# A change to a kernel

A Trainium2 kernel in raw Bass. Each change is traced through the code before it is run; then its result is given, and at the end why.

## The inputs

From the reference program:

~~~python
D_MODEL = 1024
BATCH = 1
SEQ = 512
DEPTH = 2
GRID_W = 64
HEAD_DIM = 64
QBLK = 128
EPS = 1e-6
NEG_INF = -1e30
ROPE_THETA = 10000.0
A_HEADS = 4
A_WIN_R = 8
A_WIN_C = 16
A_COL_BLK = 16
A_KEY_COLS = 32
B_HEADS = 4
B_KV_HEADS = 2
B_WINDOW = 128
T5_BUCKETS = 32
T5_MAX_DIST = 128
C_HEADS = 4
C_KV_HEADS = 2
D_HEADS = 4
D_Q_LORA = 256
D_KV_LORA = 128
D_NOPE = 64
D_ROPE = 32
D_V = 64
N_BRANCH = 4
BRANCH_W = 256
D_FF = ((8 * D_MODEL + 3 * 256 - 1) // (3 * 256)) * 256
A_W = A_HEADS * HEAD_DIM
B_QW = B_HEADS * HEAD_DIM
B_KVW = B_KV_HEADS * HEAD_DIM
C_QW = C_HEADS * HEAD_DIM
C_KVW = C_KV_HEADS * HEAD_DIM
IN_SPLITS = (A_W, A_W, A_W, B_QW, B_KVW, B_KVW, C_QW, C_KVW, C_KVW,
             D_Q_LORA, D_KV_LORA, D_ROPE, N_BRANCH * D_MODEL)
IN_WIDTH = sum(IN_SPLITS)
kernel_name = 'hybrid_gated_encoder_block'
_drawn_inputs = setup_inputs
def setup_inputs(seed: int = 0) -> dict:
    key = jax.random.key(seed)
    ks = jax.random.split(key, 20)
    f32 = jnp.float32
    def nrm(k, shape, scale):
        return jax.random.normal(k, shape, f32) * scale
    def gain(k, shape):
        return 1.0 + 0.05 * jax.random.normal(k, shape, f32)
    return {
        'x': nrm(ks[0], (BATCH, SEQ, D_MODEL), 1.0),
        'w_in': nrm(ks[1], (DEPTH, D_MODEL, IN_WIDTH), D_MODEL ** -0.5),
        'a_rpb': nrm(ks[2], (DEPTH, A_HEADS, 2 * A_WIN_R - 1, 2 * A_WIN_C - 1), 0.5),
        'b_sink': nrm(ks[3], (DEPTH, B_HEADS), 1.0),
        't5_bias': nrm(ks[4], (T5_BUCKETS, B_HEADS), 0.5),
        'c_q_norm': gain(ks[5], (DEPTH, HEAD_DIM)),
        'c_k_norm': gain(ks[6], (DEPTH, HEAD_DIM)),
        'd_q_norm': gain(ks[7], (DEPTH, D_Q_LORA)),
        'd_kv_norm': gain(ks[8], (DEPTH, D_KV_LORA)),
        'd_w_q_up': nrm(ks[9], (DEPTH, D_Q_LORA, D_HEADS * (D_NOPE + D_ROPE)), D_Q_LORA ** -0.5),
        'd_w_kv_up': nrm(ks[10], (DEPTH, D_KV_LORA, D_HEADS * (D_NOPE + D_V)), D_KV_LORA ** -0.5),
        'w_branch': nrm(ks[11], (DEPTH, N_BRANCH, BRANCH_W, D_MODEL), BRANCH_W ** -0.5),
        'w_out': nrm(ks[12], (DEPTH, D_MODEL, D_MODEL), D_MODEL ** -0.5),
        'ln_pre_mix': gain(ks[13], (DEPTH, D_MODEL)),
        'ln_post_mix': gain(ks[14], (DEPTH, D_MODEL)),
        'ln_pre_ffn': gain(ks[15], (DEPTH, D_MODEL)),
        'ln_post_ffn': gain(ks[16], (DEPTH, D_MODEL)),
        'ffn_w_gu': nrm(ks[17], (DEPTH, D_MODEL, 2 * D_FF), D_MODEL ** -0.5),
        'ffn_w_down': nrm(ks[18], (DEPTH, D_FF, D_MODEL), D_FF ** -0.5),
    }
def setup_inputs(seed=0):
    import zlib
    import numpy as np
    out = dict(_drawn_inputs(seed))
    spreads = {}
    factors = {'b_sink': 8.0, 'c_q_norm': 3.47, 'c_k_norm': 3.959, 'd_q_norm': 2.903}
    for name, (base, spread) in spreads.items():
        noise = np.random.default_rng([zlib.crc32(name.encode()), seed]).standard_normal(out[name].shape)
        drawn = base * np.exp(spread * noise) if base else spread * noise
        out[name] = __import__('jax').numpy.asarray(drawn.astype(out[name].dtype))
    for name, factor in factors.items():
        out[name] = (out[name] * factor).astype(out[name].dtype)
    return out
~~~

## The kernel

This version passes the check below. Parts that the changes do not touch are left out, as marked.

~~~python
from contextlib import ExitStack
import numpy as np
import concourse.bass as bass
from concourse import mybir
ALU = mybir.AluOpType
ACT = mybir.ActivationFunctionType
AX = mybir.AxisListType
F32 = mybir.dt.float32
F32R = mybir.dt.float32r
I32 = mybir.dt.int32
P = 128
DM = 1024
KD = DM // P
S = 512
NT = S // P
L = 2
HD = 64
# ... lines 18 to 23 left out
ROPE_THETA = 10000.0
BR = "DABC"
W_IN_AT = dict(Aq=0, Ak=256, Av=512, Bq=768, Bkv=1024, Cq=1280, Ckv=1536, Dlat=1792, gates=2208)
N_LAT = W_IN_AT["gates"] - W_IN_AT["Dlat"]
PIECES = []
for _b in BR:
    PIECES += dict(D=[("Dlat0", 4 * N_LAT), ("Dlat1", 4 * N_LAT), ("gateD0", 2048), ("Dup", 1280)], A=[("Aq", 2048), ("Ak", 2048), ("Av", 2048)],
                   B=[("Bq", 2048), ("Bkv", 2048)], C=[("Cq", 2048), ("Ckv", 2048)])[_b]
    PIECES += [(f"gate{_b}{j}", 2048) for j in range(_b == "D", 4)] + [(f"branch{_b}", 2048)]
N_FIRST = len(PIECES)
N_OUT, N_GU, N_DOWN = 4, KF, 2 * KD
OUT0 = N_FIRST
GU0 = OUT0 + N_OUT
DOWN0 = GU0 + N_GU
PIECES += [(f"out{j}", 2048) for j in range(N_OUT)] + [(f"gu{j}", 2048) for j in range(N_GU)]
PIECES += [(f"down{d}{h}", 1408) for d in range(KD) for h in range(2)]
NP_ = len(PIECES)
PIECE = {name: n for n, (name, _) in enumerate(PIECES)}
KH = KF // 2
GATE0 = {b: 16 * i for i, b in enumerate(BR)}
Y0 = {b: 16 * i + 8 for i, b in enumerate(BR)}
WOUT0 = 64
GUM0 = WOUT0 + KD
DOWNM0 = GUM0 + 2 * KF
N_MAIN = DOWNM0 + KD
WORK = []
for _b in BR:
    WORK += dict(D=["Dlat0", "Dlat1", "Dlat2"] + [f"Dq{t}" for t in range(NT)] + [f"Dkv{t}" for t in range(NT)],
                 A=["Aq0", "Aq1", "Ak0", "Ak1", "Av0", "Av1"], B=["Bq0", "Bq1", "Bk", "Bv"],
                 C=["Cq0", "Cq1", "Ckv0", "Ckv1"])[_b]
    WORK += [("score", _b, h, t) for h in range(4) for t in range(NT)]
WORK_AT = {n: i for i, n in enumerate(WORK)}
N_WORK = len(WORK)
TURN = [("stat", "pre_mix"), ("spread", "pre_mix")]
for _b in BR:
    TURN += dict(D=[("latent", c) for c in range(3)] + [(x, h) for h in range(4) for x in ("Dq", "Dk")],
                 B=["Bv0", "Bv1"], C=[("C", c) for c in range(3)]).get(_b, [])
    TURN += [("prob", _b, h, k) for h in range(4) for k in range(NT)]
for _n in ("post_mix", "pre_ffn", "post_ffn"):
    TURN += [("stat", _n), ("spread", _n)]
TURN_AT = {n: i for i, n in enumerate(TURN)}
N_TURN = len(TURN)
MIX_DVE, FFN_DVE = 3, 5
N_X = MIX_DVE + KD
X0 = KD - FFN_DVE
NORMS = ["pre_mix", "post_mix", "pre_ffn", "post_ffn"]
SPLIT = [("h", "pre_mix", d) for d in range(KD)]
for _b in BR:
    SPLIT += dict(D=[("latent", c) for c in range(3)] + [("V", "D", t) for t in range(NT)]
                  + [(x, h) for h in range(4) for x in ("Dq", "Dk")],
                  A=["Aq0", "Aq1", "Ak0", "Ak1"] + [("V", "A", t) for t in range(NT)],
                  B=["Bq0", "Bq1", "Bk"] + [("V", "B", t) for t in range(NT)],
                  C=[("V", "C", t) for t in range(NT)] + [("C", c) for c in range(3)])[_b]
    for _h in range(4):
        SPLIT += [("prob", _b, _h, k) for k in range(NT)]
        SPLIT += [("o", _b, _h // 2)] if _h % 2 else []
SPLIT += [("merged", d) for d in range(KD)] + [("h", "pre_ffn", d) for d in range(KD)]
ACT0 = len(SPLIT)
SPLIT += [("act", j) for j in range(KF)]
SPLIT_AT = {n: i for i, n in enumerate(SPLIT)}
N_SPLIT = len(SPLIT)
COPY = [f"Dlat{t}" for t in range(NT)] + [f"Dq{t}" for t in range(NT)] + [f"Dk{t}" for t in range(NT)] + ["Cq0", "Cq1", "Ckv0", "Ckv1"]
COPY_AT = {n: i for i, n in enumerate(COPY)}
# ... lines 87 to 97 stand in the diff
    assert points[-1] == 8 * STEPS
    return points
GATE_POINTS = {b: gate_points(b) for b in BR}
def gate_point(b, h, n):
    return len(GATE_BEFORE[b]) + 9 * h + n
def gates_after(b, t):
    return (t,) if banded(b) else range(NT) if t == NT - 1 else ()
def gate_tiles(b, point):
    before = GATE_POINTS[b][point - 1] if point else 0
    return range(before // STEPS, GATE_POINTS[b][point] // STEPS)
def banded(b):
    return b in "AB"
def window(b, t):
    return range(max(0, t - 1), min(NT, t + 2)) if banded(b) else range(NT)
PARAMS = {}
_at = 0
for _n, _w in (("pre_mix", 8), ("post_mix", 8), ("pre_ffn", 8), ("post_ffn", 8), ("latent", 3), ("sink", 4), ("cq", 64), ("ck", 64)):
    PARAMS[_n] = (_at, _at + _w)
    _at += _w
N_PARAM = _at
CONST = {}
_at = 0
for _n, _w in (("ident", P), ("mean", 1), ("cosC", NT * 32), ("sinC", NT * 32), ("cosD", NT * 16), ("sinD", NT * 16),
               ("maskA", 3 * 48)):
    CONST[_n] = (_at, _at + _w)
    _at += _w
N_CONST = _at
BIAS_X = 512
RPB_ROW = 64
RPB_HEAD = 15 * RPB_ROW
N_RPB = 4 * RPB_HEAD + RPB_ROW
N_CHAIN = 256
def at(l, per_layer, n):
    return l * per_layer + n
def view(ap, dims):
    return bass.AP(tensor=ap.tensor, offset=ap.offset, ap=[list(ap.ap[0])] + [list(d) for d in dims])
def program(nc, stream, x_in, const_in, params_in, rpb_in, t5_in, hot_in, out):
    stream = stream.rearrange("l n p c -> (l n) p c")
    rpb_line = nc.dram_tensor("rpb_line", (16, N_RPB), F32).ap()
    t5_first = nc.dram_tensor("t5_first", (4, BIAS_X), F32).ap()
    t5_line = nc.dram_tensor("t5_line", (P, 4 * BIAS_X), F32).ap()
    base = (nc.sbuf_base + 31) // 32 * 32
    def sb(name, shape, dt, offset):
        size = 4 * int(np.prod(shape[1:]))
        assert base + offset + size <= nc.sbuf_usable_end, (name, base + offset + size)
        return nc.alloc_sbuf_tensor_at(name, shape, dt, offset=base + offset)
    K = 1024
    x = sb("x", [P, KD, S], F32, 0)
    h_hi = sb("h_hi", [P, KD, S], F32R, 16 * K)
    h_lo = sb("h_lo", [P, KD, S], F32R, 32 * K)
    raw = sb("raw", [P, 2, 2048], F32, 48 * K)
    w_hi = sb("w_hi", [P, 2, 2048], F32R, 64 * K)
    w_lo = sb("w_lo", [P, 2, 2048], F32R, 80 * K)
    Z = 96 * K
    gates = sb("gates", [P, KD, S], F32, Z)
    merged = sb("merged", [P, KD, S], F32, Z + 16 * K)
    o_hi = sb("o_hi", [P, 2, S], F32R, Z + 32 * K)
    o_lo = sb("o_lo", [P, 2, S], F32R, Z + 36 * K)
    prob = sb("prob", [P, NT, S], F32, Z + 40 * K)
    pt_hi = sb("pt_hi", [P, 2, S], F32R, Z + 48 * K)
    pt_lo = sb("pt_lo", [P, 2, S], F32R, Z + 52 * K)
    yt = sb("yt", [P, 2, S], F32, Z + 52 * K)
# ... lines 160 to 181 left out
    V = Z + 88 * K
# ... lines 183 to 193 left out
    def scratch(name, offset):
        return dict(sq=sb(f"sq_{name}", [P, 2, S], F32, offset), sum=sb(f"sum_{name}", [P, S], F32, offset + 4 * K))
    norm_z, norm_h = scratch("z", Z + 16 * K), scratch("h", 32 * K)
    norm_f = dict(sq=sb("sq_f", [P, KD, S], F32, Z + 40 * K), sum=sb("sum_f", [P, S], F32, Z + 56 * K))
    scratch_of = dict(pre_mix=norm_f, post_mix=norm_z, pre_ffn=norm_f, post_ffn=norm_h)
    kept_h = sb("kept_h", [P, KD, S], F32, 16 * K)
    kept_of = dict(post_mix=gates, post_ffn=kept_h)
# ... lines 201 to 208 left out
    r_token = tiny[:, 72:76]
# ... lines 210 to 213 left out
    with ExitStack() as ctx:
# ... lines 215 to 219 left out
        work = [psum(f"work{i}") for i in range(3)]
        turn = [psum(f"turn{i}") for i in range(2)]
        pv = psum("pv")
        ffn_bank = [main, work[:2]]
# ... lines 224 to 276 left out
        def value_place(part, b, t):
            place = part[:, t, :, :].rearrange("p a (c d) -> p a c d", d=HD)[:, :, 0:3:2, :]
# ... lines 279 to 305 left out
        def _(pool):
# ... lines 307 to 317 left out
            ends = dict(Dup=(work_done, "Dkv3"),
                        Aq=(work_done, "Aq1"), Ak=(work_done, "Ak1"), Av=(work_done, "Av1"), Bq=(work_done, "Bq1"),
                        Bkv=(work_done, "Bv"), Cq=(work_done, "Cq1"), Ckv=(work_done, "Ckv1"))
            def free_after(l, n):
# ... lines 322 to 326 left out
                if name in ends:
                    return work_done, at(l, N_WORK, WORK_AT[ends[name][1]] + 1)
# ... lines 329 to 352 left out
        def _(pe):
            pe.sem_inc(main_done, 1)
            pe.wait_ge(t5_loaded, 32)
            pe.matmul(work[0][0:4, :], t5[:, :], hot[:, :], start=True, stop=True).then_inc(t5_mm, 1)
# ... lines 357 to 375 left out
            def wait_work(l, w):
# ... lines 377 to 385 left out
                elif n[:3] == "Ckv":
                    wait_split(l, ("V", "C", 2 * int(n[3]) + 1))
                elif n in COPY:
                    pe.wait_ge(copied, at(l, N_COPY, COPY_AT[n] + 1))
                elif n[:3] == "Dkv":
                    wait_split(l, ("V", "D", int(n[3])))
                elif n[:2] == "Av":
                    wait_split(l, ("V", "A", 2 * int(n[2]) + 1))
                else:
                    wait_split(l, n)
            def wait_turn(l, t):
# ... lines 397 to 408 left out
                elif n in ("Bv0", "Bv1"):
                    wait_split(l, ("V", "B", 2 * int(n[2]) + 1))
# ... lines 411 to 431 left out
            def spread(l, name):
# ... lines 433 to 435 left out
                for tt in range(NT):
                    mm = pe.matmul(turn[t % 2][:, P * tt:P * tt + P], view(r_out[:, tt:], [[0, P]]), ident, start=True, stop=True)
# ... lines 438 to 454 left out
            def by_feature(l, name, n, col, width):
                w = WORK_AT[name]
                wait_work(l, w)
                for k in range(KD):
                    a = width * k + col
                    mm = three(work[w % 3][:, :], w_hi[:, n % 2, a:a + P], w_lo[:, n % 2, a:a + P],
                               h_hi[:, k, :], h_lo[:, k, :], k == 0, k == KD - 1)
                mm.then_inc(work_done, 1)
            def by_token(l, name, n, tiles, col, cols, width):
                w = WORK_AT[name]
                wait_work(l, w)
                for i, t in enumerate(tiles):
                    dst = work[w % 3][:, i * cols:(i + 1) * cols]
# ... lines 468 to 478 left out
            def queries(b, h):
                if b == "D":
                    return qd_hi[0:DQK, h, :], qd_lo[0:DQK, h, :]
                a = HD * (h % 2)
                return qa_hi[a:a + HD, h // 2, :], qa_lo[a:a + HD, h // 2, :]
            def keys(b, h):
                if b == "D":
                    return kd_hi[0:DQK, h, :], kd_lo[0:DQK, h, :]
                a, j = HD * (h % 2), h // 2 if b == "A" else 0
                return ka_hi[a:a + HD, j, :], ka_lo[a:a + HD, j, :]
            def head(l, b, h):
                (q_h, q_l), (k_h, k_l) = queries(b, h), keys(b, h)
                for t in range(NT):
                    w = WORK_AT[("score", b, h, t)]
# ... lines 493 to 495 left out
                    three(work[w % 3][:, 0:n], q_h[:, P * t:P * t + P], q_l[:, P * t:P * t + P],
# ... lines 497 to 507 left out
                def values(k):
# ... lines 509 to 513 left out
                    v = slice(HD * (h % 2), HD * (h % 2) + P)
# ... lines 515 to 547 left out
            with pe.Fori(0, L) as l:
                for t in range(3):
                    wait_work(l, WORK_AT[f"Dlat{t}"])
                for k in range(KD):
# ... lines 552 to 555 left out
                    for t in range(NT):
                        mm = three((work[t] if t < 3 else pv)[:, 0:N_LAT],
# ... lines 558 to 564 left out
                gate_steps(l, "D", 0)
                spread(l, "pre_mix")
                gate_steps(l, "D", 1)
# ... lines 568 to 570 left out
                gate_steps(l, "D", 2)
                n = PIECE["Dup"]
                wait_piece(l, n)
                for t in range(NT):
                    w = WORK_AT[f"Dq{t}"]
                    wait_work(l, w)
                    for j in range(2):
                        if t == 0:
                            wait_split(l, ("latent", j))
                        mm = three(work[w % 3][:, 0:384], lat_hi[:, j, P * t:P * t + P], lat_lo[:, j, P * t:P * t + P],
# ... lines 581 to 583 left out
                for t in range(NT):
                    w = WORK_AT[f"Dkv{t}"]
                    wait_work(l, w)
                    three(work[w % 3][:, :], lat_hi[:, 2, P * t:P * t + P], lat_lo[:, 2, P * t:P * t + P],
                          w_hi[:, n % 2, 768:1280], w_lo[:, n % 2, 768:1280], True, True).then_inc(work_done, 1)
                gate_steps(l, "D", 3)
                pe.wait_ge(copied, at(l, N_COPY, COPY_AT["Dk3"] + 1))
                for h in range(4):
                    for i, (name, tm, count) in enumerate((("Dq", dq_tm, 4), ("Dk", dk_tm, 3))):
                        pe.wait_ge(latents, at(l, 4, count))
                        turn_tiles(l, (name, h), [tm[:, t, DQK * h:DQK * h + DQK] for t in range(NT)], DQK)
                        gate_steps(l, "D", 4 + 2 * h + i)
                for h in range(4):
                    wait_split(l, ("Dk", h))
                    head(l, "D", h)
                branch_out(l, "D")
# ... lines 600 to 606 left out
                for h in range(4):
                    if h == 0:
                        wait_split(l, "Ak1")
                    head(l, "A", h)
                branch_out(l, "A")
# ... lines 612 to 620 left out
                for h in range(4):
                    if h == 0:
                        wait_split(l, "Bk")
                    head(l, "B", h)
                branch_out(l, "B")
# ... lines 626 to 628 left out
                wait_piece(l, PIECE["Ckv"])
                by_token(l, "Ckv0", PIECE["Ckv"], (0, 1), 0, 256, 256)
                by_token(l, "Ckv1", PIECE["Ckv"], (2, 3), 0, 256, 256)
                gate_steps(l, "C", 0)
                for j in range(3):
                    pe.wait_ge(c_ready, at(l, 2, 1 + j // 2))
                    turn_tiles(l, ("C", j), [c_tm[:, t, P * j:P * j + P] for t in range(NT)])
                    gate_steps(l, "C", 1 + j)
                for h in range(4):
                    if h == 0:
                        wait_split(l, ("C", 2))
                    head(l, "C", h)
                branch_out(l, "C")
# ... lines 642 to 700 left out
        def _(act):
# ... lines 702 to 707 left out
            def wait_work_done(l, name):
                act.wait_ge(work_done, at(l, N_WORK, WORK_AT[name] + 1))
# ... lines 710 to 737 left out
            def gate_tanh(l, b, point):
                for j in gate_tiles(b, point):
                    act.wait_ge(gate_scaled, at(l, 4 * KD, KD * BR.index(b) + j + 1))
                    act.activation(gates[:, j, :], gates[:, j, :], ACT.Tanh, scale=0.5).then_inc(tanh_done, 1)
            def value_parts(l, b, t, src, scale=1.0):
                hi(l, ("V", b, t), value_place(v_hi, b, t), src, scale)
            def head(l, b, h):
                q0 = 16 * BR.index(b) + 4 * h
                for t in range(NT):
                    w = WORK_AT[("score", b, h, t)]
                    n = P * len(window(b, t))
                    src = prob[:, t, 0:n] if banded(b) else work[w % 3][:, 0:n]
                    act.wait_ge(max_done, at(l, 64, q0 + t + 1))
                    e = act.activation(prob[:, t, 0:n], src, ACT.Exp, bias=negmax[:, t:t + 1], accum_out=sums[:, t:t + 1])
                    if b == "B":
                        e = act.activation(esink[:, t:t + 1], param("sink", h), ACT.Exp, bias=negmax[:, t:t + 1])
                    e.then_inc(exp_done, 1)
                    for n in gates_after(b, t):
                        gate_tanh(l, b, gate_point(b, h, n))
                for k in range(NT):
# ... lines 758 to 761 left out
                    gate_tanh(l, b, gate_point(b, h, 4 + k))
                if h % 2:
                    act.wait_ge(pv_done, at(l, 9, 1 + 2 * BR.index(b) + h // 2 + 1))
                    dst, src = o_hi[:, h // 2, :], pv[:, :]
                    if b == "B":
                        dst, src = in_blocks(dst), in_sequence(src)
                    hi(l, ("o", b, h // 2), dst, src)
                gate_tanh(l, b, gate_point(b, h, 8))
# ... lines 770 to 775 left out
            with act.Fori(0, L) as l:
# ... lines 777 to 786 left out
                banks = work + [pv]
                for t in range(NT):
                    r = r_token[:, t:t + 1]
# ... lines 790 to 792 left out
                for t in range(NT):
                    assert next(copies) == f"Dlat{t}"
                    act.activation(d_tm[:, t, :], banks[t][:, 0:N_LAT], ACT.Copy, scale=r_token[:, t:t + 1]).then_inc(copied, 1)
                act.wait_ge(t5_sem, 16 * l + 32)
                act.dma_start(bias_b[:, :, :], bass.AP(tensor=t5_line.tensor, offset=P - 1,
                                                       ap=[[4 * BIAS_X - 1, P], [BIAS_X, 4], [1, 384]])).then_inc(t5_ready, 16)
                gate_tanh(l, "D", 0)
                for j in range(3):
                    wait_turn_done(l, ("latent", j))
                    hi(l, ("latent", j), lat_hi[:, j, :], turn[TURN_AT[("latent", j)] % 2][:, :], param("latent", j))
                gate_tanh(l, "D", 1)
                gate_tanh(l, "D", 2)
                for t in range(NT):
                    wait_work_done(l, f"Dq{t}")
                    copy(l, f"Dq{t}", dq_tm[:, t, :], work[WORK_AT[f"Dq{t}"] % 3][:, 0:384])
                act.wait_ge(v_clear, at(l, 2, 2))
                for t in range(NT):
                    wait_work_done(l, f"Dkv{t}")
                    kv = work[WORK_AT[f"Dkv{t}"] % 3][:, :].rearrange("p (h c) -> p h c", h=4)
                    copy(l, f"Dk{t}", dk_tm[:, t, :].rearrange("p (h c) -> p h c", h=4)[:, :, 0:HD], kv[:, :, 0:HD])
                    value_parts(l, "D", t, view(kv[:, :, HD:P], [[2 * P, 2], [P, 2], [1, HD]]))
                gate_tanh(l, "D", 3)
                for h in range(4):
                    wait_turn_done(l, ("Dq", h))
                    hi(l, ("Dq", h), qd_hi[0:DQK, h, :], turn[TURN_AT[("Dq", h)] % 2][0:DQK, :], DQK ** -0.5)
                    wait_turn_done(l, ("Dk", h))
                    hi(l, ("Dk", h), kd_hi[0:DQK, h, :], turn[TURN_AT[("Dk", h)] % 2][0:DQK, :])
                for h in range(4):
                    head(l, "D", h)
                for name, dst, scale in (("Aq", qa_hi, HD ** -0.5), ("Ak", ka_hi, 1.0)):
                    for j in range(2):
                        n = FEATURE.index(f"{name}{j}")
                        act.wait_ge(feature_done, at(l, len(FEATURE), n + 1))
                        hi(l, f"{name}{j}", dst[:, j, :], feature[:, n, :], scale)
                        if n == 0:
                            act.wait_ge(rpb_sem, 16 * l + 16)
                            for r in range(ROWS):
                                act.dma_start(rpb[16 * r:16 * r + 16, :, :],
                                              bass.AP(tensor=rpb_line.tensor, offset=(7 - r) * RPB_ROW + 15,
                                                      ap=[[N_RPB - 1, 16], [RPB_HEAD, 4], [1, 512]])).then_inc(rpb_in_place, 16)
                for j in range(2):
                    wait_work_done(l, f"Av{j}")
                    for i in range(2):
                        src = work[WORK_AT[f"Av{j}"] % 3][:, 256 * i:256 * i + 256].rearrange("p (a c d) -> p a c d", a=2, c=2)
                        value_parts(l, "A", 2 * j + i, src, r_token[:, 2 * j + i:2 * j + i + 1])
                for h in range(4):
                    head(l, "A", h)
                for j, (name, dst, scale) in enumerate((("Bq0", qa_hi[:, 0, :], HD ** -0.5), ("Bq1", qa_hi[:, 1, :], HD ** -0.5),
                                                        ("Bk", ka_hi[:, 0, :], 1.0))):
                    act.wait_ge(feature_done, at(l, len(FEATURE), FEATURE.index(name) + 1))
                    hi(l, name, dst, feature[:, j, :], scale)
                for t in range(NT):
                    wait_turn_done(l, f"Bv{t // 2}")
                    src = turn[TURN_AT[f"Bv{t // 2}"] % 2][:, P * (t % 2):P * (t % 2) + P]
                    value_parts(l, "B", t, src.rearrange("p (c d) -> p c d", d=HD))
                for h in range(4):
                    head(l, "B", h)
                def copy_tiles(name, cols, at_col):
                    wait_work_done(l, name)
                    assert next(copies) == name
                    for t in (2 * int(name[-1]), 2 * int(name[-1]) + 1):
                        e = act.activation(c_tm[:, t, at_col:at_col + cols], work[WORK_AT[name] % 3][:, 256 * (t % 2):256 * (t % 2) + cols],
                                           ACT.Copy, scale=r_token[:, t:t + 1])
                    e.then_inc(copied, 1)
                copy_tiles("Cq0", 256, 0)
                copy_tiles("Cq1", 256, 0)
                for j in range(2):
                    copy_tiles(f"Ckv{j}", P, 256)
# ... lines 861 to 867 stand in the diff
                    if j < 2:
# ... lines 869 to 876 stand in the diff
                    act.wait_ge(merged_done, at(l, 3 * KD, 2 * KD + d + 1))
                    hi(l, ("merged", d), h_hi[:, d, :], merged[:, d, :], 0.5)
                keep(l, "post_mix")
                ffn_input(l)
                with act.Fori(0, KF // 2) as i:
                    for s in range(2):
                        act.wait_ge(ffn_scaled, l * KF + 2 * i + s + 3)
                        act.activation(ffn_t[:, s, :], ffn_g[:, s, :], ACT.Tanh, scale=0.5).then_inc(ffn_tanh, 1)
                        act.wait_ge(ffn_full, l * KF + 2 * i + s + 1)
                        act.sem_inc(waited, 1)
                        act.activation(act_hi[:, bass.ds(2 * i + s, 1), :].rearrange("p a s -> p (a s)"), ffn_g[:, s, :],
                                       ACT.Copy).then_inc(hi_done, 1)
                keep(l, "post_ffn")
        @block.vector
        def _(dve):
            dve.sem_inc(ffn_scaled, 2)
            dve.sem_inc(ffn_up, 2)
            dve.wait_ge(t5_mm, 1)
            dve.tensor_copy(t5_row[:, :], work[0][0:4, :]).then_inc(t5_copied, 1)
            dve.sem_inc(x_dve, X0)
            for d in range(KD):
                dve.wait_ge(x_loaded[d // 2], 16)
                dve.sem_inc(x_dve, 1)
            dve.wait_ge(loaded, 16)
            steps = [0]
            def step(l, ins):
                ins.then_inc(chain, 1)
                steps[0] += 1
                dve.wait_ge(chain, at(l, N_CHAIN, steps[0]))
            splits = iter(SPLIT)
            def lo(l, name, dst, src, part, scale=None, after=None):
                assert next(splits) == name
                dve.wait_ge(hi_done, at(l, N_SPLIT, SPLIT_AT[after or name] + 1))
                if scale is None:
                    dve.tensor_tensor(dst, src, part.bitcast(F32), ALU.subtract).then_inc(lo_done, 1)
                else:
                    dve.scalar_tensor_tensor(out=dst, in0=src, scalar=scale, in1=part.bitcast(F32),
                                             op0=ALU.mult, op1=ALU.subtract).then_inc(lo_done, 1)
            def feature_tile(l, name, in_order=False):
                n = FEATURE.index(name)
                dve.wait_ge(work_done, at(l, N_WORK, WORK_AT[name] + 1))
                dst, src, factors = feature[:, n % 4, :], work[WORK_AT[name] % 3][:, :], r_all[:, :]
                if in_order:
                    dst, src, factors = in_sequence(dst), in_blocks(src), in_blocks(factors)
                dve.tensor_tensor(dst, src, factors, ALU.mult).then_inc(feature_done, 1)
            def gate_scale(l, b, point):
                for j in gate_tiles(b, point):
                    if j == 0 and b != BR[0]:
                        dve.wait_ge(y_used, at(l, 4 * KD, KD * BR.index(b)))
                    m = GATE0[b] + j
                    dve.wait_ge(main_done, at(l, N_MAIN, m + 2))
                    dve.tensor_tensor(gates[:, j, :], main[m % 2][:, :], r_all[:, :], ALU.mult).then_inc(gate_scaled, 1)
            def root(l, n, last=None):
                v, y, t = r_in[:, 0:n], r_out[:, 0:n], r_tmp[:, 0:n]
                step(l, dve.tensor_scalar(y.bitcast(I32), v.bitcast(I32), -0.5, float(0x5F3759DF), ALU.mult, ALU.add))
                for i in range(3):
                    step(l, dve.tensor_tensor(t, y, y, ALU.mult))
                    step(l, dve.scalar_tensor_tensor(out=t, in0=t, scalar=-0.5, in1=v, op0=ALU.mult, op1=ALU.mult))
                    e = dve.scalar_tensor_tensor(out=y, in0=t, scalar=1.5, in1=y, op0=ALU.add, op1=ALU.mult)
                    if i == 2 and last is not None:
                        e.then_inc(last, 1)
                    else:
                        step(l, e)
            def sum_squares(l, name, tiles):
                base = dict(pre_mix=0, post_mix=KD, pre_ffn=2 * KD - 1, post_ffn=3 * KD - 1)[name]
# ... lines 942 to 961 left out
            def mixer_input(l):
# ... lines 963 to 965 left out
                token_factor(l, "pre_mix", r_token)
# ... lines 967 to 978 left out
            def wait_work_done(l, name):
                dve.wait_ge(work_done, at(l, N_WORK, WORK_AT[name] + 1))
            def value_parts(l, b, t, src, scale=None):
                last = t if b == "D" else t | 1
                lo(l, ("V", b, t), value_place(v_lo, b, t), src, value_place(v_hi, b, t), scale, after=("V", b, last))
            def norm_and_rotate(l, g0, n, gain):
                x = c_tm[:, :, HD * g0:HD * (g0 + n)]
                heads = x.rearrange("p t (g d) -> p t g d", d=HD)
                squares = c_sq[:, 0:NT * HD * n]
                step(l, dve.tensor_tensor(squares.rearrange("p (t d) -> p t d", t=NT), x, x, ALU.mult))
                step(l, dve.tensor_reduce(r_in[:, 0:NT * n], squares.rearrange("p (g d) -> p g d", d=HD), AX.X, ALU.add))
                step(l, dve.tensor_scalar(r_in[:, 0:NT * n], r_in[:, 0:NT * n], 1.0 / HD, EPS, ALU.mult, ALU.add))
                root(l, NT * n)
                step(l, dve.tensor_tensor(heads, heads, view(r_out, [[n, NT], [1, n], [0, HD]]), ALU.mult))
                step(l, dve.tensor_tensor(heads, heads, view(param(gain, 0, HD), [[0, NT], [0, n], [1, HD]]), ALU.mult))
# ... lines 994 to 1004 left out
            def window_bias(l, h):
                a, blocks = 0, ((1, 2), (0, 3), (0, 2))
                for v, (b0, nb) in enumerate(blocks):
                    src = view(rpb[:, h, 16 * b0:], [[16, nb], [RPB_ROW, ROWS], [1, 16]])
                    mask = view(c("maskA")[:, 48 * v + 16 * b0:], [[16, nb], [0, ROWS], [1, 16]])
# ... lines 1010 to 1012 left out
            def head(l, b, h):
                q0, w0 = 16 * BR.index(b) + 4 * h, WORK_AT[("score", b, h, 0)]
                def maximum(t):
                    n = P * len(window(b, t))
                    scores = work[(w0 + t) % 3][:, 0:n]
# ... lines 1018 to 1021 left out
                    if b == "A":
# ... lines 1023 to 1032 left out
                def normalise(t):
                    n = P * len(window(b, t))
                    dve.wait_ge(exp_done, at(l, 64, q0 + t + 1))
                    if b == "B":
# ... lines 1037 to 1040 left out
                for t in range(NT):
                    maximum(t)
                    if t:
                        normalise(t - 1)
                    if t == NT - 1:
                        normalise(t)
                    for n in gates_after(b, t):
                        gate_scale(l, b, gate_point(b, h, n))
                for k in range(NT):
                    qs = [q for q in range(NT) if k in window(b, q)]
                    a, z = P * qs[0], P * (qs[-1] + 1)
                    lo(l, ("prob", b, h, k), pt_lo[:, k % 2, a:z], turn[TURN_AT[("prob", b, h, k)] % 2][:, a:z], pt_hi[:, k % 2, a:z])
                    gate_scale(l, b, gate_point(b, h, 4 + k))
                if h % 2:
                    j = h // 2
                    dst, src, part = o_lo[:, j, :], pv[:, :], o_hi[:, j, :]
                    if b == "B":
                        dst, src, part = in_blocks(dst), in_sequence(src), in_blocks(part)
                    lo(l, ("o", b, j), dst, src, part)
                gate_scale(l, b, gate_point(b, h, 8))
            def gate_outputs(l, b):
                def merged_lo(d):
                    lo(l, ("merged", d), h_lo[:, d, :], merged[:, d, :], h_hi[:, d, :], 0.5)
                for d in range(KD):
                    m = Y0[b] + d
                    dve.wait_ge(main_done, at(l, N_MAIN, m + 2))
                    dve.wait_ge(tanh_done, at(l, 4 * KD, KD * BR.index(b) + d + 1))
                    dst = merged[:, d, :] if b == BR[0] else yt[:, d % 2, :]
                    if b != BR[0] and d >= 2:
                        dve.wait_ge(merged_done, at(l, 3 * KD, KD * (BR.index(b) - 1) + d - 1))
                    dve.scalar_tensor_tensor(out=dst, in0=gates[:, d, :], scalar=1.0, in1=main[m % 2][:, :],
                                             op0=ALU.add, op1=ALU.mult).then_inc(y_used, 1)
                    if b != BR[0]:
                        dve.wait_ge(y_used, at(l, 4 * KD, KD * BR.index(b) + d + 1))
                        dve.tensor_tensor(merged[:, d, :], merged[:, d, :], yt[:, d % 2, :], ALU.add).then_inc(merged_done, 1)
                    if b == BR[-1] and d >= KD - 2:
                        merged_lo(d - (KD - 2))
                for d in range(2, KD) if b == BR[-1] else ():
                    merged_lo(d)
            with dve.Fori(0, L) as l:
                dve.wait_ge(params_in_place, 16 * l + 16)
                mixer_input(l)
                for part in (v_hi, v_lo):
                    dve.memset(part[:, :, :, HD:2 * HD].rearrange("p a b c -> p (a b) c").bitcast(F32), 0.0).then_inc(v_clear, 1)
                gate_scale(l, "D", 0)
                dve.wait_ge(lat_squared, at(l, 1, 1))
                dve.tensor_scalar(r_in[:, 0:NT], r_in[:, 0:NT], 1.0 / QL, EPS, ALU.mult, ALU.add)
                step(l, dve.tensor_scalar(r_in[:, NT:2 * NT], r_in[:, NT:2 * NT], 1.0 / KVL, EPS, ALU.mult, ALU.add))
                root(l, 2 * NT)
                dve.wait_ge(copied, at(l, N_COPY, COPY_AT["Dlat3"] + 1))
                for i, (lo_c, hi_c) in enumerate(((0, QL), (QL, QL + KVL))):
                    dve.tensor_tensor(d_tm[:, :, lo_c:hi_c], d_tm[:, :, lo_c:hi_c],
                                      view(r_out[:, NT * i:], [[1, NT], [0, hi_c - lo_c]]), ALU.mult).then_inc(latents, 1)
                cos, sin = (c(n).rearrange("p (t c) -> p t c", t=NT) for n in ("cosD", "sinD"))
                k1, k2 = d_tm[:, :, 384:400], d_tm[:, :, 400:416]
                kr = [rope_d[:, i, 0:64].rearrange("p (t c) -> p t c", t=NT) for i in range(4)]
                for i, (a1, a2) in enumerate(((k1, cos), (k2, sin), (k2, cos), (k1, sin))):
                    e = dve.tensor_tensor(kr[i], a1, a2, ALU.mult)
                step(l, e)
                k_out = dk_tm[:, :, :].rearrange("p t (h c) -> p t h c", h=4)
                wide = [view(rope_d[:, i, 0:64], [[16, NT], [0, 4], [1, 16]]) for i in range(4)]
                dve.tensor_tensor(k_out[:, :, :, 64:80], wide[0], wide[1], ALU.subtract)
                dve.tensor_tensor(k_out[:, :, :, 80:96], wide[2], wide[3], ALU.add).then_inc(latents, 1)
                for j in range(3):
# ... lines 1105 to 1110 stand in the diff
                wcos, wsin = (view(c(n), [[16, NT], [0, 4], [1, 16]]) for n in ("cosD", "sinD"))
                qr = [rope_d[:, i, :].rearrange("p (t h c) -> p t h c", t=NT, h=4) for i in range(4)]
                for i, (a1, a2) in enumerate(((q1, wcos), (q2, wsin), (q2, wcos), (q1, wsin))):
                    e = dve.tensor_tensor(qr[i], a1, a2, ALU.mult)
# ... lines 1115 to 1123 stand in the diff
                    lo(l, ("Dk", h), kd_lo[0:DQK, h, :], turn[TURN_AT[("Dk", h)] % 2][0:DQK, :], kd_hi[0:DQK, h, :])
                for h in range(4):
                    head(l, "D", h)
                gate_outputs(l, "D")
                for n, (dst, part, scale) in enumerate(((qa_lo[:, 0, :], qa_hi[:, 0, :], HD ** -0.5), (qa_lo[:, 1, :], qa_hi[:, 1, :], HD ** -0.5),
                                                        (ka_lo[:, 0, :], ka_hi[:, 0, :], None), (ka_lo[:, 1, :], ka_hi[:, 1, :], None))):
                    feature_tile(l, FEATURE[n])
                    lo(l, FEATURE[n], dst, feature[:, n, :], part, scale)
                dve.wait_ge(rpb_in_place, 128 * l + 128)
                window_bias(l, 0)
                for t in range(NT):
                    assert next(splits) == ("V", "A", t)
                    dve.wait_ge(hi_done, at(l, N_SPLIT, SPLIT_AT[("V", "A", t | 1)] + 1))
                    for a in range(2):
                        src = work[WORK_AT[f"Av{t // 2}"] % 3][:, 256 * (t % 2) + P * a:256 * (t % 2) + P * a + P]
                        e = dve.scalar_tensor_tensor(out=value_place(v_lo, "A", t)[:, a], in0=src.rearrange("p (c d) -> p c d", d=HD),
                                                     scalar=r_token[:, t:t + 1], in1=value_place(v_hi, "A", t)[:, a].bitcast(F32),
                                                     op0=ALU.mult, op1=ALU.subtract)
                    e.then_inc(lo_done, 1)
                for h in range(4):
                    if h:
                        window_bias(l, h)
                    head(l, "A", h)
                gate_outputs(l, "A")
                dve.wait_ge(t5_ready, 16 * l + 16)
                for n, (dst, part, scale) in enumerate(((qa_lo[:, 0, :], qa_hi[:, 0, :], HD ** -0.5), (qa_lo[:, 1, :], qa_hi[:, 1, :], HD ** -0.5),
                                                        (ka_lo[:, 0, :], ka_hi[:, 0, :], None))):
                    feature_tile(l, FEATURE[4 + n], True)
                    lo(l, FEATURE[4 + n], dst, feature[:, n, :], part, scale)
                feature_tile(l, "Bv", True)
                for t in range(NT):
                    value_parts(l, "B", t, turn[TURN_AT[f"Bv{t // 2}"] % 2][:, P * (t % 2):P * (t % 2) + P].rearrange("p (c d) -> p c d", d=HD))
                for h in range(4):
                    head(l, "B", h)
# ... lines 1158 to 1178 stand in the diff
                output_factor(l, "post_mix")
                for d in range(KD + 2):
                    if d < KD:
                        add_output(l, "post_mix", d, d, d < MIX_DVE)
                    if d >= 2:
                        lo(l, ("h", "pre_ffn", d - 2), h_lo[:, d - 2, :], x[:, d - 2, :], h_hi[:, d - 2, :], param("pre_ffn", d - 2))
                sum_squares(l, "pre_ffn", KD)
                token_factor(l, "pre_ffn")
                step(l, dve.tensor_copy(r_ffn[:, :], factor("pre_ffn")))
                dve.sem_inc(waited, 1)
                with dve.Fori(0, KF // 2) as i:
                    for s in range(2):
                        n = l * KF + 2 * i + s
                        gate_bank, up_bank = ffn_bank[s]
                        dve.wait_ge(main_done, l * N_MAIN + 4 * i + (GUM0 + 2 * s + 2))
                        dve.wait_ge(lo_done, l * N_SPLIT + 2 * i + (ACT0 + s - 1))
                        dve.tensor_tensor(ffn_g[:, s, :], gate_bank[:, :], r_ffn[:, :], ALU.mult).then_inc(ffn_scaled, 1)
                        dve.wait_ge(ffn_tanh, n + 1)
                        dve.scalar_tensor_tensor(out=ffn_g[:, s, :], in0=ffn_t[:, s, :], scalar=1.0, in1=ffn_g[:, s, :],
                                                 op0=ALU.add, op1=ALU.mult).then_inc(ffn_gate, 1)
                        dve.wait_ge(ffn_gate, n + 1)
                        dve.wait_ge(main_done, l * N_MAIN + 4 * i + (GUM0 + 2 * s + 3))
                        dve.tensor_tensor(ffn_t[:, s, :], up_bank[:, :], r_ffn[:, :], ALU.mult).then_inc(ffn_up, 1)
                        dve.wait_ge(ffn_up, n + 3)
                        dve.scalar_tensor_tensor(out=ffn_g[:, s, :], in0=ffn_g[:, s, :], scalar=0.5, in1=ffn_t[:, s, :],
                                                 op0=ALU.mult, op1=ALU.mult).then_inc(ffn_full, 1)
                        dve.wait_ge(hi_done, l * N_SPLIT + 2 * i + (ACT0 + s + 1))
                        j = bass.ds(2 * i + s, 1)
                        dve.tensor_tensor(act_lo[:, j, :].rearrange("p a s -> p (a s)"), ffn_g[:, s, :],
                                          act_hi[:, j, :].rearrange("p a s -> p (a s)").bitcast(F32), ALU.subtract).then_inc(lo_done, 1)
                output_factor(l, "post_ffn")
                for i, d in enumerate([*range(FFN_DVE, KD), *range(FFN_DVE)]):
                    add_output(l, "post_ffn", d, i, d < FFN_DVE)
                dve.wait_ge(x_dve, at(l, N_X, N_X + MIX_DVE + FFN_DVE))
                dve.sem_inc(x_dve, X0)
                dve.sem_inc(chain, N_CHAIN - steps[0])
def weight_stream(w_in, w_q, w_kv, w_branch, w_out, w_gu, w_down):
    def piece(w):
        k, n = w.shape
        return w.reshape(k // P, P, n).transpose(1, 0, 2).reshape(P, -1)
    def order(heads):
        return heads.reshape(4, HD, -1)[[0, 2, 1, 3]].reshape(4 * HD, -1)
    stream = np.zeros((L, NP_, P, 2048), np.float32)
    for l in range(L):
        for n, (name, size) in enumerate(PIECES):
            if name == "Dup":
                p = np.concatenate([piece(w_q[l]), w_kv[l]], axis=1)
            elif name.startswith("Dlat"):
                a = 4 * P * int(name[4])
                p = piece(w_in[l][a:a + 4 * P, W_IN_AT["Dlat"]:W_IN_AT["gates"]])
            elif name.startswith("gate"):
                a = W_IN_AT["gates"] + "ABCD".index(name[4]) * DM + 256 * int(name[5])
                p = piece(w_in[l][:, a:a + 256])
            elif name.startswith("branch"):
                w = w_branch[l]["ABCD".index(name[6])]
                p = piece(order(w) if name[6] in "BC" else w)
            elif name.startswith("out"):
                p = piece(w_out[l][:, 256 * int(name[3:]):256 * int(name[3:]) + 256])
            elif name.startswith("gu"):
                j = P * int(name[2:])
                p = piece(np.concatenate([w_gu[l][:, j:j + P], w_gu[l][:, DFF + j:DFF + j + P]], axis=1))
            elif name.startswith("down"):
                d, h = int(name[4]), int(name[5])
# ... lines 1242 to 1260 left out
def constants():
# ... lines 1262 to 1272 left out
    for n, ang in (("C", axial), ("D", angles(tok, ROPE))):
# ... lines 1274 to 1284 left out
def kernel(x, w_in, a_rpb, b_sink, t5_bias, c_q_norm, c_k_norm, d_q_norm, d_kv_norm, d_w_q_up, d_w_kv_up,
# ... lines 1286 to 1308 left out
    arrays = dict(
# ... lines 1310 to 1320 left out
~~~

## The check

Each version is built for the chip and then run in the instruction-level simulator with its race detector on. The run must end, and the outputs must be finite and agree with the reference within bounds. A version can fail by a data race, a semaphore race, a deadlock, NaN or inf, wrong values, a read of memory that it has not written, or a refusal by the build. The simulator fills memory that was never written with NaN and refuses most reads of bytes that still belong to an earlier tile.

## Change 1, to the kernel above

~~~diff
--- before.py
+++ after.py
@@ -87,11 +87,11 @@
 N_COPY = len(COPY)
 FEATURE = ["Aq0", "Aq1", "Ak0", "Ak1", "Bq0", "Bq1", "Bk", "Bv"]
 STEPS = 3 * KD
-GATE_BEFORE = dict(D=[24, 48, 48, 72, 73, 75, 76, 78, 79, 81, 82, 84], A=[0], B=[0], C=[38, 42, 46, 50])
+GATE_BEFORE = dict(D=[24, 48, 48, 72, 73, 75, 76, 78, 79, 81, 82, 84], A=[0], B=[0], C=[44, 48, 52, 56])
 def gate_points(b):
     a_b = (9, 9, 9, 9, 3, 3, 3, 3, 0), (8, 8, 8, 8, 3, 3, 2, 2, 6)
     heads, last = dict(A=a_b, B=a_b, D=((3, 3, 3, 6, 3, 3, 2, 4, 0), (3, 3, 2, 5, 2, 2, 2, 2, 6)),
-                       C=((4, 4, 4, 9, 4, 4, 3, 4, 0), (3, 3, 3, 8, 3, 3, 2, 3, 6)))[b]
+                       C=((4, 4, 4, 8, 4, 4, 2, 4, 0), (4, 4, 3, 8, 3, 3, 2, 3, 4)))[b]
     points = list(GATE_BEFORE[b])
     for n in 3 * heads + last:
         points.append(points[-1] + n)
@@ -861,7 +861,6 @@
                     for t in (2 * j, 2 * j + 1):
                         src = work[WORK_AT[f"Ckv{j}"] % 3][:, 256 * (t % 2) + P:256 * (t % 2) + 2 * P]
                         value_parts(l, "C", t, src.rearrange("p (c d) -> p c d", d=HD), r_token[:, t:t + 1])
-                gate_tanh(l, "C", 0)
                 for j in range(3):
                     wait_turn_done(l, ("C", j))
                     src = turn[TURN_AT[("C", j)] % 2][:, :]
@@ -869,8 +868,8 @@
                         hi(l, ("C", j), qa_hi[:, j, :], src, HD ** -0.5)
                     else:
                         hi(l, ("C", j), ka_hi[:, 0, :], src)
-                for j in range(3):
-                    gate_tanh(l, "C", 1 + j)
+                for j in range(4):
+                    gate_tanh(l, "C", j)
                 for h in range(4):
                     head(l, "C", h)
                 for d in range(KD):
@@ -1105,6 +1104,9 @@
                     lo(l, ("latent", j), lat_lo[:, j, :], turn[TURN_AT[("latent", j)] % 2][:, :], lat_hi[:, j, :], param("latent", j))
                 gate_scale(l, "D", 1)
                 gate_scale(l, "D", 2)
+                for t in range(NT):
+                    kv = work[WORK_AT[f"Dkv{t}"] % 3][:, :].rearrange("p (h c) -> p h c", h=4)
+                    value_parts(l, "D", t, view(kv[:, :, HD:P], [[2 * P, 2], [P, 2], [1, HD]]))
                 dve.wait_ge(copied, at(l, N_COPY, COPY_AT["Dq3"] + 1))
                 q = dq_tm[:, :, :].rearrange("p t (h c) -> p t h c", h=4)
                 q1, q2 = q[:, :, :, 64:80], q[:, :, :, 80:96]
@@ -1115,9 +1117,6 @@
                 step(l, e)
                 dve.tensor_tensor(q1, qr[0], qr[1], ALU.subtract)
                 dve.tensor_tensor(q2, qr[2], qr[3], ALU.add).then_inc(latents, 1)
-                for t in range(NT):
-                    kv = work[WORK_AT[f"Dkv{t}"] % 3][:, :].rearrange("p (h c) -> p h c", h=4)
-                    value_parts(l, "D", t, view(kv[:, :, HD:P], [[2 * P, 2], [P, 2], [1, HD]]))
                 gate_scale(l, "D", 3)
                 for h in range(4):
                     lo(l, ("Dq", h), qd_lo[0:DQK, h, :], turn[TURN_AT[("Dq", h)] % 2][0:DQK, :], qd_hi[0:DQK, h, :], DQK ** -0.5)
@@ -1158,21 +1157,20 @@
                 gate_outputs(l, "B")
                 dve.wait_ge(copied, at(l, N_COPY, COPY_AT["Cq1"] + 1))
                 norm_and_rotate(l, 0, 4, "cq")
+                for t in range(NT):
+                    src = work[WORK_AT[f"Ckv{t // 2}"] % 3][:, 256 * (t % 2) + P:256 * (t % 2) + 2 * P]
+                    value_parts(l, "C", t, src.rearrange("p (c d) -> p c d", d=HD), r_token[:, t:t + 1])
                 dve.wait_ge(copied, at(l, N_COPY, COPY_AT["Ckv1"] + 1))
                 dve.wait_ge(c_ready, at(l, 2, 1))
                 norm_and_rotate(l, 4, 2, "ck")
-                for t in range(NT):
-                    src = work[WORK_AT[f"Ckv{t // 2}"] % 3][:, 256 * (t % 2) + P:256 * (t % 2) + 2 * P]
-                    value_parts(l, "C", t, src.rearrange("p (c d) -> p c d", d=HD), r_token[:, t:t + 1])
-                gate_scale(l, "C", 0)
                 for j in range(3):
                     src = turn[TURN_AT[("C", j)] % 2][:, :]
                     if j < 2:
                         lo(l, ("C", j), qa_lo[:, j, :], src, qa_hi[:, j, :], HD ** -0.5)
                     else:
                         lo(l, ("C", j), ka_lo[:, 0, :], src, ka_hi[:, 0, :])
-                for j in range(3):
-                    gate_scale(l, "C", 1 + j)
+                for j in range(4):
+                    gate_scale(l, "C", j)
                 for h in range(4):
                     head(l, "C", h)
                 gate_outputs(l, "C")
~~~

### Trace

1. Hunks in order.
 - (a) `GATE_BEFORE["C"]` goes from [38, 42, 46, 50] to [44, 48, 52, 56], and the per-head C counts change. This touches the gate step schedule, banks `main[0..1]`, `main_done`, `gate_scaled` and `tanh_done`.
 - (b) ScalarE: `gate_tanh(l, "C", 0)` moves from before the three `hi(l, ("C", j), ...)` to after them, merged into one loop over four points.
 - (c) VectorE, branch D: the four `value_parts(l, "D", t, ...)` move ahead of the Dq rotation (`work` banks, `v_lo`, `hi_done`, `lo_done`).
 - (d) VectorE, branch C: the `value_parts` of C move between the "cq" and "ck" norms. `gate_scale(l, "C", 0)` moves after the three `lo(l, ("C", j), ...)`.

2. Hunk (a), totals. `STEPS = 3 * KD` = 24, and the assertion needs 8 * 24 = 192. The new first tuple sums to 4+4+4+8+4+4+2+4+0 = 34, three times 102. The last tuple sums to 4+4+3+8+3+3+2+3+4 = 34. 56 + 102 + 34 = 192, so `points[-1] == 8 * STEPS` holds. Each tuple has 9 entries, matching `len(GATE_BEFORE[b]) + 9 * h + n`. The build-time assertion closes.

3. Hunk (a), tiles at each point. `gate_tiles` gives `range(before // STEPS, GATE_POINTS[b][point] // STEPS)`.
 - Point 0, steps 0 to 43: tile 0 is finished and 20 steps of tile 1 are done.
 - Point 1, steps 44 to 47: tile 1 is finished.
 - Point 2, steps 48 to 51: none finished, but the first four steps of tile 2 are issued.
 - Point 3, steps 52 to 55: tile 2 continues.
 In the old table the points ended at 38, 42, 46 and 50, so step 48, the first of tile 2, fell in point 3. It now falls in point 2.

4. Banks behind those tiles. `m = GATE0[b] + j` and `main[m % 2]`. `GATE0["C"]` = 48, so tile 0 is m = 48 in `main[0]`, tile 1 is m = 49 in `main[1]`, and tile 2 is m = 50 in `main[0]` again. There are two main banks: `ffn_bank = [main, work[:2]]` is unpacked as `gate_bank, up_bank`. Tile 2 may therefore start only after VectorE has read tile 0, with `dve.tensor_tensor(gates[:, j, :], main[m % 2][:, :], ...).then_inc(gate_scaled, 1)`.

5. Is that read reached in time on VectorE? The new C order is: `norm_and_rotate` cq, four `value_parts`, `norm_and_rotate` ck, `lo` for C0, C1 and C2, then `gate_scale(l, "C", j)` for j = 0 to 3. So the read of tile 0 comes after `lo(l, ("C", 2), ...)`. That call executes `dve.wait_ge(hi_done, at(l, N_SPLIT, SPLIT_AT[after or name] + 1))` for ("C", 2).

6. Who raises `hi_done` for ("C", 2)? ScalarE, in `hi(l, ("C", j), ka_hi[:, 0, :], src)` at j = 2, after `wait_turn_done(l, ("C", j))`. That needs TensorE to have run `turn_tiles(l, ("C", 2), ...)`.

7. TensorE trips of the unchanged loop `for j in range(3)`.
 - Before it: `gate_steps(l, "C", 0)` does steps 0 to 43 in `main[0]` and `main[1]`. Their former contents, m = 46 and 47, are outputs 6 and 7 of branch B, read in `gate_outputs(l, "B")` before VectorE enters C. This proceeds.
 - j = 0: `c_ready` 1, turn C0, then `gate_steps(l, "C", 1)` finishes tile 1. This proceeds.
 - j = 1: `c_ready` 1, turn C1, then `gate_steps(l, "C", 2)` reaches step 48, tile 2, bank `main[0]`. It needs `gate_scaled` for tile 0.
 - j = 2: turn C2 is issued only after that.

8. Does the circle close? TensorE at step 48 waits for VectorE `gate_scale` of C tile 0. VectorE is in `lo` of ("C", 2), waiting for `hi_done`. ScalarE is in `wait_turn_done` for ("C", 2). TensorE's turn C2 stands behind step 48 in program order, and the Trainium skill's TensorE page states that matmuls start and complete in program order, with only weight loads pulled ahead. The three engines wait on each other in layer l = 0, with no dependence on timing.

9. Is the TensorE wait certain? The body of `gate_steps` is left out, so its wait line cannot be quoted. If the wait were absent, the first matmul of tile 2 would overwrite `main[0]` while nothing orders VectorE's read of tile 0, and the fault would be a race instead. The two-bank reuse throughout the heads, and `pe.sem_inc(main_done, 1)` seeding a count that VectorE waits on as `m + 2`, fit a tile-by-tile handshake. A wait at the tile's start is the form consistent with the reuse.

10. Would the old order have avoided this? Old `gate_scale(l, "C", 0)` stood before `lo` of C0 and consumed tile 0 (24 ≤ 38). Old step 48 was issued in point 3, after turn C2. Both protections are gone: the table moved the start of tile 2 to point 2, and the read moved past `lo` C2.

11. Hunk (b): ScalarE tanh of tile 0 after `hi` C2. It waits on `gate_scaled`, and no C turn depends on it. `range(4)` calls points 0 to 3, with tiles 0, 1, none, none. By itself this adds no wait that closes a loop.

12. Hunk (c): does the D move block? `lo` for ("V", "D", t) waits `hi_done` of the same t, since `last = t if b == "D"`. ScalarE reaches it after the Dq copies, `v_clear` = 2 and `copy` of Dk t. The memsets that raise `v_clear` are earlier on VectorE. TensorE's Dkv tiles need freed work banks, and moving the `lo` earlier frees them sooner. ScalarE's part there needs nothing from the Dq rotation. `SPLIT` lists V of D after the latents and before ("Dq", h), so `next(splits)` still matches. The rotation then waits `copied` at "Dq3", already met. Gate point 3 of D starts tile 2 at step 48, and `gate_scale` points 0 and 1 consume tiles 0 and 1 before it. Closed.

13. Hunk (d), the values: `SPLIT` for C has V t before ("C", c), so the assertion holds. `lo` waits `hi_done` for `t | 1`, and ScalarE does these after both Ckv copies, which do not depend on the ck norm. No `step` calls are added, so the chain counts are unchanged, and the ck norm still waits `c_ready` 1. Closed.

14. Weighing: the circle of steps 5 to 8 is met in the first layer on every schedule. The alternative, a race on `main[0]`, arises only if the unprinted `gate_steps` does not wait for its bank. The forecast is a deadlock among TensorE, VectorE and ScalarE at C point 2.

Verdict before the run: it deadlocks (chance of passing: 4 in 100).

### Result

The version deadlocked.

~~~text
DeadlockException: Deadlock detected!
simulate(): machine quiescent with 7 timeline(s) still parked — deadlock:
  Core 0: DVE waits for ACT, ACT waits for PE, PE waits for DVE.
  The program has branches, so an instruction said to be still to come may never run.
  Core 0: DVE is stuck at I-7794 (TensorTensor, kernel.py:910): hi_done (Sem115) is 98 and must be >= 99. ACT I-4755 (Activation, kernel.py:705) adds 1 on each pass of its loop, and ACT is stuck in that loop at I-5526; 134 more instructions would add to it.
  Core 0: ACT is stuck at I-5526 (Activation, kernel.py:705): turn_done (Sem113) is 65 and must be >= 66. PE I-946 (Matmult, kernel.py:418) adds 1 on each pass of its loop, and PE is stuck in that loop at I-3465; 87 more instructions would add to it.
  Core 0: PE is stuck at I-3465 (RegisterAlu, just before kernel.py:451): gate_scaled (Sem134) is 24 and must be >= 25. DVE I-6121 (TensorTensor, kernel.py:927) adds 1 on each pass of its loop, and DVE is stuck in that loop at I-7794; 31 more instructions would add to it.
  Core 0: PL is stuck at I-556 (EventSemaphore, just before kernel.py:313): main_done (Sem110) is 51 and must be >= 53. PE I-973 (Matmult, kernel.py:451) adds 1 on each pass of its loop, and PE is stuck in that loop at I-3465; 77 more instructions would add to it.
  Core 0: SP is stuck at I-8611 (FusedRegOps, just before kernel.py:288): piece_split (Sem109) is 30 and must be >= 31. PL I-251 (TensorTensor, kernel.py:316) adds 1 on each pass of its loop, and PL is stuck in that loop at I-556; 41 more instructions would add to it.
~~~

## Trying a fix

Step 8 found this circle. By the lists, `hi_done` 99 and `turn_done` 66 are ("C", 2) in layer 0. `gate_scaled` 25 is C's tile 0, after eight tiles each of D, A and B. Step 48 must follow turn C2, so the third entry of C's table is the fault.

~~~diff
--- before.py
+++ after.py
@@ -88,5 +88,5 @@
 FEATURE = ["Aq0", "Aq1", "Ak0", "Ak1", "Bq0", "Bq1", "Bk", "Bv"]
 STEPS = 3 * KD
-GATE_BEFORE = dict(D=[24, 48, 48, 72, 73, 75, 76, 78, 79, 81, 82, 84], A=[0], B=[0], C=[44, 48, 52, 56])
+GATE_BEFORE = dict(D=[24, 48, 48, 72, 73, 75, 76, 78, 79, 81, 82, 84], A=[0], B=[0], C=[44, 48, 48, 56])
 def gate_points(b):
     a_b = (9, 9, 9, 9, 3, 3, 3, 3, 0), (8, 8, 8, 8, 3, 3, 2, 2, 6)
~~~

Point 2 becomes empty, as D's already is, and point 3 issues steps 48 to 55 after turn C2. TensorE's wait there no longer blocks the `hi` and `lo` that precede `gate_scale` of tile 0. The total stays 192, and tiles 0 and 1 still finish at points 0 and 1. In the heads, each bank's earlier tile is scaled before its next start. A race hidden behind the deadlock in the moved value splits remains possible, but their waits look sufficient. Chance of passing: 91 in 100.

The patched version passed the check.

The patch cures the fault: point 2 is empty and tile 2 starts after turn C2. The try's "Step 48 must follow turn C2" holds only while `gate_scale` of tile 0 stands behind `lo` of ("C", 2); moving that read earlier would also break the circle. TensorE's `gate_steps` calls inside the heads stand in left-out lines, so the try's sentence on the heads rests on the table, on VectorE's printed calls and on the run. Given up: steps 48 to 51 between turns C1 and C2. The kept reorders passed together, none tested alone; the patched version was not run on a chip.

## Why change 1 failed

The rule comes from the code and the message: an engine may not wait for an increment that another engine makes only after work which the waiting engine itself issues later. Before the change, either of two things protected these lines: tile 0 was read ahead of the `lo` calls, and tile 2 started in point 3. The waits are the program's own, so a chip would hang too (not run); the Trainium skill's page on debugging hangs lists unsatisfiable semaphore waits as a cause.

The trace in hindsight. The forecast was right, and steps 5 to 8 decided it. One clause is false: step 13 says that ScalarE does the C values after both Ckv copies, but the `for t in (2 * j, 2 * j + 1)` loop stands inside `for j in range(2)`, so V 0 and V 1 come after the Ckv0 copy and before the Ckv1 copy. The closing stands, because neither copy depends on the ck norm. Step 9 rested on the left-out body of `gate_steps` and inferred the bank wait from the two-bank reuse; the message settles it, since PE is parked on `gate_scaled`, which also rules out the alternative race on `main[0]`. `main_done` 51 fits step 7: the seed of 1 plus m = 0 to 49 done, with m = 50 not finished. The closings of steps 11 to 13 fit the patched version, which keeps the ScalarE move, the D reorder and the C value reorder, and also the later `gate_scale` of tile 0.

To carry over. When a change reschedules matmul steps over two alternating banks or moves the reads that free them, find the point at which each tile starts and check that the read of the tile two before it, which frees the bank, does not sit behind a result that the matmul engine issues only after that point.
